# A change to a kernel

A Trainium2 kernel in Tile. Each change is traced through the code before it is run; then its result is given, and at the end why.

## The inputs

From the reference program:

~~~python
D_MODEL = 2048
BATCH = 1
SEQ = 256
DEPTH = 1
HEAD_DIM = 128
BRANCH_W = D_MODEL // 2
N_BRANCH = 3
NSA_HEADS = BRANCH_W // HEAD_DIM
NSA_KV_HEADS = NSA_HEADS // 4
NSA_GROUP = NSA_HEADS // NSA_KV_HEADS
CMP_BLOCK = 32
CMP_STRIDE = 16
SEL_BLOCK = 64
SEL_TOPK = 16
WINDOW = 512
Q_BLOCK = 128
SEL_QCHUNK = 16
SB_HEADS = BRANCH_W // HEAD_DIM
HG_DK = 128
HG_DV = 128
HG_HEADS = BRANCH_W // HG_DV
HG_CHUNK = 64
D_FF = 256 * ((8 * D_MODEL // 3 + 255) // 256)
CONV_W = 3
REL_BUCKETS = 32
REL_MAX_DIST = 128
EPS = 1e-6
NEG = -1e30
TINY = 1e-30
NSA_Q = NSA_HEADS * HEAD_DIM
NSA_KV = NSA_KV_HEADS * HEAD_DIM
NSA_GATE = 3 * NSA_HEADS
SB_W = SB_HEADS * HEAD_DIM
HG_KW = HG_HEADS * HG_DK
HG_VW = HG_HEADS * HG_DV
SPLIT_SIZES = (NSA_Q,) + (NSA_KV,) * 6 + (NSA_GATE,) + (SB_W,) * 3 + (HG_KW, HG_KW, HG_VW, HG_VW, N_BRANCH * D_MODEL)
IN_COLS = sum(SPLIT_SIZES)
N_HEADS = 4
BRANCH_WIDTH = N_HEADS * HEAD_DIM
N_BRANCHES = 4
DIFF_DIM = HEAD_DIM // 2
IDX_HEADS = 16
def setup_inputs(seed=0):
    out = dict(first_inputs(seed))
    for name, value in second_inputs(seed + 1).items():
        if name != "x":
            out[name + "_2"] = value
    return out
def setup_inputs(seed=0):
    import zlib
    import numpy as np
    out = dict(_drawn_inputs(seed))
    spreads = {}
    factors = {'norm_attn': 3.96,
     'nsa_q_gain': 8.0,
     'nsa_k_gain': 8.0,
     'cmp_pos': 8.0,
     'rel_bias': 7.347,
     'hg_norm_gain': 8.0,
     'norm_ffn': 4.158,
     'conv_b': 4.206,
     'diff_lq1_2': 64.0,
     'diff_lk1_2': 6.183,
     'diff_lq2_2': 42.048,
     'diff_lk2_2': 31.096,
     'diff_subln_w_2': 42.788,
     'norm_w_2': 3.713,
     'fox_b_f_2': 8.0}
    for name, (base, spread) in spreads.items():
        noise = np.random.default_rng([zlib.crc32(name.encode()), seed]).standard_normal(out[name].shape)
        drawn = base * np.exp(spread * noise) if base else spread * noise
        out[name] = jnp.asarray(drawn.astype(out[name].dtype))
    for name, factor in factors.items():
        out[name] = (out[name] * factor).astype(out[name].dtype)
    return out
~~~

## The kernel

This version passes the check below. Parts that the changes do not touch are left out, as marked.

~~~python
import math
import numpy as np
import concourse.bass as bass
import concourse.tile as tile
from concourse import mybir
F32 = mybir.dt.float32
F32R = mybir.dt.float32r
I32 = mybir.dt.int32
AF = mybir.ActivationFunctionType
ALU = mybir.AluOpType
AX = mybir.AxisListType
PSUM = bass.MemoryType.PSUM
T, D, P = 256, 2048, 128
KD = D // P
# ... lines 15 to 17 left out
NEG = -1e30
TINY = 1e-30
SCALE = 128.0 ** -0.5
SEGS = ((0, 128, 0), (128, 384, 1))
C1 = {"q": 0, "kc": 1024, "ks": 1536, "kw": 2048, "g": 2560, "qs": 2584, "ks_": 3608, "vs_": 4632,
      "qh": 5656, "fh": 6680, "ih": 7704, "gh": 8728, "gate": 9752}
C2 = {"z": 0, "gate": 2048, "dsa": 10240, "iq": 11776, "ik": 12800, "fox": 12880, "ff": 14416,
      "dif": 14420, "dil": 15956}
FFN_GROUPS = ((0, 12), (12, 12), (24, 12), (36, 8))
def _bucket(dist, max_dist):
    n = np.maximum(dist, 0)
    d = np.maximum(n, 1).astype(np.float32)
    big = 16 + (np.log(d / np.float32(16)) / np.float32(math.log(max_dist / 16)) * np.float32(16)).astype(np.int32)
    return np.where(n < 16, n, np.minimum(big, 31))
CST = {}
def constants():
    cols, at = [], 0
    def put(name, a):
        nonlocal at
        a = np.asarray(a, np.float32).reshape(P, -1)
        CST[name] = (at, a.shape[1])
        at += a.shape[1]
        cols.append(a)
    s, t = np.arange(P)[:, None], np.arange(P)[None, :]
    put("ident", s == t)
# ... lines 43 to 49 stand in the diff
    lev = []
    for h in (1, 2, 4, 8, 16, 32, 64):
        same = s // (2 * h) == t // (2 * h)
        lev.append(same & (s % (2 * h) < h) & (t % (2 * h) >= h))
    put("levels", np.stack(lev, 1))
    put("reset", np.broadcast_to((np.arange(T) % P != 0), (P, T)))
    sel = np.zeros((P, 4, P))
    for h in range(4):
        sel[h, h] = 1.0
# ... lines 59 to 65 stand in the diff
        hot[32, k * 384:(k + 1) * 384] = dist < 0
# ... lines 67 to 78 stand in the diff
    return c128, hot, aug
class Kern:
    def __init__(self, tc, a, taps=None):
# ... lines 82 to 87 left out
    def spawn(self, gen):
        self.bg.append(gen)
        return gen
# ... lines 91 to 102 left out
    def finish(self, *gens):
        while any(g in self.bg for g in gens):
            self.tick()
    def r4(self, shape, dt=F32, name="r4"):
        return self.p4.tile(shape, dt, name=name, tag="r4")
    def ps(self, shape, name="pa"):
        return self.pa.tile(shape, F32, name=name, tag="pa")
    def wk(self, shape, tag, dt=F32, bufs=None):
        return self.work.tile(shape, dt, name=tag, tag=tag, bufs=bufs)
    def small(self, n=8):
        return self.work.tile([P, n], F32, name="sm", tag="sm%d" % n, bufs=16)
    def act(self, out, in_, f, **kw):
        return self.nc.scalar.activation(out, in_, f, **kw)
    def split(self, H, L, src, scale=None):
        if scale is None:
            self.act(H, src, AF.Copy)
            self.nc.vector.tensor_tensor(L, src, H.bitcast(F32), op=ALU.subtract)
        else:
            self.act(H, src, AF.Copy, scale=scale)
            self.nc.vector.scalar_tensor_tensor(L, src, scale, H.bitcast(F32), op0=ALU.mult, op1=ALU.subtract)
    def logsig(self, y, x, t):
        self.act(t, x, AF.Abs)
        self.act(t, t, AF.Exp, scale=-1.0)
        self.act(t, t, AF.Ln, bias=1.0)
        self.nc.vector.scalar_tensor_tensor(y, x, 0.0, t, op0=ALU.min, op1=ALU.subtract)
    def sigmoid(self, y, x, t):
        self.logsig(y, x, t)
        self.act(y, y, AF.Exp)
    def rsqrt(self, out, ms, tmp, newton=True, eps=None):
        v = self.nc.vector
        eps = self.eps[:ms.shape[0]] if eps is None else eps
        self.act(out, ms, AF.Ln, bias=eps)
        self.act(out, out, AF.Exp, scale=-0.5)
        if newton:
            v.scalar_tensor_tensor(tmp, ms, EPS, out, op0=ALU.add, op1=ALU.mult)
            v.tensor_tensor(tmp, tmp, out, op=ALU.mult)
            v.tensor_scalar(tmp, tmp, -0.5, 1.5, op0=ALU.mult, op1=ALU.add)
            v.tensor_tensor(out, out, tmp, op=ALU.mult)
    def load_w(self, srcs, nk, width):
        raw = self.stg.tile([P, 4, 512], F32, name="raw", tag="raw", bufs=3)
# ... lines 143 to 145 left out
        H = self.stg.tile([P, 4, 512], F32R, name="wh", tag="wh", bufs=2)
        L = self.stg.tile([P, 4, 512], F32R, name="wl", tag="wl", bufs=2)
        self.split(H[:, :nk, :width], L[:, :nk, :width], raw[:, :nk, :width])
        return H, L
    def stream(self, srcs, nk, width, pieces, X, ticks=2):
        te = self.nc.tensor
        views = [(o, s.rearrange("(j p) n -> p j n", p=P)) for o, s in srcs]
        for q in range(0, nk, 4):
            m = min(4, nk - q)
            H, L = self.load_w([(o, s[:, q:q + m, :]) for o, s in views], m, width)
            for kind, off, n, out, tb, first, last in pieces:
                for j in range(m):
                    k = q + j
                    x = X(k)
                    st, sp = k == 0 and first, k == nk - 1 and last
# ... lines 161 to 172 left out
        return self.pstr.tile(shape, F32, name="st", tag="st")
    def chunk_b(self, src, nk, X, ev, ntile=4, ticks=2):
        tiles, pieces = [], []
        for i in range(0, ntile, 2):
            m = min(2, ntile - i)
            t = self.pst([P, 2, T])
            tiles.append((i, m, t))
            for u in range(m):
                pieces.append(("B", (i + u) * P, P, t[:, u, :], 0, u == 0, u == m - 1))
        self.stream([(0, src)], nk, ntile * P, pieces, X, ticks)
        for i, m, t in tiles:
            ev(i, t[:, :m, :])
    def chunk_a(self, src, nk, X, ev, width=512, ticks=2):
        tiles, pieces = [], []
        for tb in range(2):
            t = self.pst([P, 512])
            tiles.append((tb, t))
            pieces.append(("A", 0, width, t[:, :width], tb, True, True))
        self.stream([(0, src)], nk, width, pieces, X, ticks)
        for tb, t in tiles:
            ev(tb, t[:, :width])
    def ev_b(self, dst, mul=None):
        def ev(i, ps):
            m = ps.shape[1]
            rb = self.rstd_b[:, None, :].to_broadcast([P, m, T])
            if mul is None:
                self.nc.vector.tensor_tensor(dst[:, i:i + m, :], ps, rb, op=ALU.mult)
            else:
                self.nc.vector.scalar_tensor_tensor(dst[:, i:i + m, :], ps, mul, rb, op0=ALU.mult, op1=ALU.mult)
        return ev
    def ev_a(self, dst):
        def ev(tb, ps):
            self.act(dst[:, tb, :], ps, AF.Copy, scale=self.rstd_t[:, tb:tb + 1])
        return ev
    def setup(self, ctx):
        tc, nc, a = self.tc, self.nc, self.a
        E = ctx.enter_context
        self.cp = E(tc.tile_pool(name="const", bufs=1))
        self.stg = E(tc.tile_pool(name="stg", bufs=2))
        self.p4 = E(tc.tile_pool(name="p4", bufs=25))
        self.work = E(tc.tile_pool(name="work", bufs=2))
        self.pstr = E(tc.tile_pool(name="pstr", bufs=4, space=PSUM))
        self.pa = E(tc.tile_pool(name="pa", bufs=4, space=PSUM))
        self.dram = E(tc.tile_pool(name="dram", bufs=1, space=bass.MemoryType.DRAM))
        nc.scalar.preload_act_table_set("natural_log_exp_and_others")
        self.eps = self.cp.tile([P, 1], F32, name="eps")
# ... lines 219 to 255 stand in the diff
        nc.gpsimd.dma_start(out=rel[:32, 0:8], in_=a["rel_bias"])
        nc.gpsimd.dma_start(out=rel[:32, 8:20], in_=a["rel_bias_2"])
        nc.gpsimd.dma_start(out=rel[32:34, :], in_=a["aug"])
        self.vec = []
        for k, (c0, nh) in enumerate(((0, 8), (8, 12))):
            p1 = self.ps([P, 512])
            nc.tensor.matmul(p1[:nh, :384], lhsT=rel[:, c0:c0 + nh], rhs=hot[:, k * 384:(k + 1) * 384],
                             start=True, stop=True)
            vs = self.wk([P, 384], "pt", bufs=4)
            nc.vector.tensor_copy(vs[:nh], p1[:nh, :384])
# ... lines 266 to 286 stand in the diff
            src = a["conv_w"][0, j] if j < 3 else a["conv_b"][0]
            nc.gpsimd.dma_start(out=rw[:88, :], in_=src.rearrange("(j p) -> j p", p=P))
            pt = self.ps([P, 512])
            nc.tensor.transpose(pt[:, :88], rw[:88, :], self.ident[:88, :88])
            nc.vector.tensor_copy(self.cwt[:, j, :], pt[:, :88])
    def cst_tile(self, name, parts=P):
        at, w = CST[name]
        t = self.r4([P, w], name=name)
        self.nc.gpsimd.dma_start(out=t[:parts], in_=self.a["cst"][:parts, at:at + w])
        return t
    def load_bias(self, k, nh):
        v = self.vec[k]
        self.biases = []
        for h in range(0, nh, 4):
            b, r = self.r4([P, 4, T], name="bias"), self.r4([P, 4, T], name="biasr")
            src = bass.AP(tensor=v.tensor, offset=v.offset + h * 384, ap=[[1, P], [384, 4], [1, T]])
            self.nc.gpsimd.dma_start(out=r, in_=src)
            for i in range(0, 4, 2):
                pb = self.ps([P, 2, T])
                self.nc.tensor.matmul(pb.rearrange("p a t -> p (a t)"), lhsT=self.flip,
# ... lines 307 to 349 stand in the diff
        for i in range(3):
            nc.tensor.transpose(pt[:, i * P:(i + 1) * P], pr[:, i * P:(i + 1) * P], self.ident)
        o = self.wk([P, 384], "pt", bufs=4)
        self.act(o, pt[:, :384], AF.Copy)
# ... lines 354 to 358 left out
    def scores(self, q, k):
        te = self.nc.tensor
        s = self.ps([P, 512])
        te.matmul(s[:, 0:P], lhsT=q[:, 0:P], rhs=k[:, 0:P], start=True, stop=True)
        te.matmul(s[:, P:384], lhsT=q[:, P:T], rhs=k, start=True, stop=True)
        return s
# ... lines 365 to 367 left out
        for lo, hi, i in SEGS:
# ... lines 369 to 371 left out
        for lo, hi, i in SEGS:
# ... lines 373 to 379 left out
        for lo, hi, i in SEGS:
            self.nc.vector.tensor_scalar(e[:, lo:hi], e[:, lo:hi], c[:, i:i + 1], None, op0=ALU.mult)
    def head_norm(self, x, y, n, gains, newton=False):
        nc = self.nc
        for i in range(0, n, 2):
            sq = self.wk([P, 2, T], "sq", bufs=2)
            self.act(sq, x[:, i:i + 2, :], AF.Square)
            pm = self.ps([P, 512])
# ... lines 388 to 398 left out
    def nsa_prep(self, KC, NK):
        nc, v = self.nc, self.nc.vector
        gg = self.wk([P, 4], "gg", bufs=1)
# ... lines 402 to 405 left out
        for j in range(2):
            blk = self.r4([P, 32, 30], name="blk")
            pos = self.gcol["pos"] + 32 * j
            for g in range(2):
                for hf in range(2):
                    src = KC[:, 2 * j + g, hf * 16:hf * 16 + 240].rearrange("p (n l) -> p l n", l=16)
# ... lines 412 to 431 left out
            pt = self.ps([P, 512])
# ... lines 433 to 445 left out
            if j == 0:
                pk = self.ps([P, 512])
                nc.tensor.matmul(pk[:, :30], lhsT=w2, rhs=hj, start=True, stop=True)
                kc = self.wk([P, 30], "kc", bufs=1)
                sq = self.wk([P, 30], "kcs", bufs=1)
                v.tensor_copy(kc, pk[:, :30])
                self.act(sq, kc, AF.Square)
                yield
                pm = self.ps([P, 512])
# ... lines 455 to 462 stand in the diff
                    pk = self.ps([P, 4, P])
                    for h in range(4):
                        nc.tensor.matmul(pk[:, h, :], lhsT=hj[:, g * 4 + h, :], rhs=w2, start=True, stop=True)
                    self.act(self.vcmp[:, g * 4:g * 4 + 4, :], pk, AF.Copy)
            yield
    def nsa_group(self, g, Q, NK, V, G, O):
        nc, v = self.nc, self.nc.vector
# ... lines 470 to 484 stand in the diff
        v.tensor_scalar(m[:, 0, :], m[:, 0, :], -1e29, -1.0, op0=ALU.max, op1=ALU.mult)
        for tb in range(2):
            v.tensor_tensor(pc[:, tb, :, 0:15], pc[:, tb, :, 0:15], m8[0][:, tb, :, None].to_broadcast([P, 4, 15]), op=ALU.add)
        for tb in range(2):
            self.act(pc[:, tb, :, 0:15], pc[:, tb, :, 0:15], AF.Exp)
        v.tensor_reduce(m8[1], pcv, axis=AX.X, op=ALU.add)
        v.tensor_scalar(m[:, 1, :], m[:, 1, :], TINY, None, op0=ALU.max)
        v.reciprocal(m[:, 2, :], m[:, 1, :])
        gv = G.rearrange("p b (h c) -> p b h c", c=3)
        v.tensor_tensor(m8[2], m8[2], gv[:, :, g * 4:g * 4 + 4, 0], op=ALU.mult)
        for tb in range(2):
            v.tensor_tensor(pc[:, tb, :, 0:15], pc[:, tb, :, 0:15], m8[2][:, tb, :, None].to_broadcast([P, 4, 15]), op=ALU.mult)
        yield
        pt = self.ps([P, 512])
        for tb in range(2):
# ... lines 500 to 556 left out
    def hg_group(self, g, q, f, vi, go, O):
        nc, v = self.nc, self.nc.vector
        B = self.r4([P, 4, T], name="hb")
        K = self.r4([P, 4, T], name="hk")
        self.logsig(B, f, K)
        yield
        v.scalar_tensor_tensor(K, f, 0.0, K, op0=ALU.max, op1=ALU.add)
        self.act(K, K, AF.Exp, scale=-1.0)
# ... lines 565 to 568 left out
        self.logsig(go, go, self.r4([P, 4, T], name="lg"))
# ... lines 570 to 584 left out
        for li, hw in enumerate((1, 2, 4, 8, 16, 32, 64)):
            E = self.r4([P, 4, T], name="he")
            w = 2 * hw
            ev, bv, qv, kv = view(E, w), view(b, w), view(q, w), view(K, w)
# ... lines 589 to 609 left out
        E = self.r4([P, 4, T], name="he")
# ... lines 611 to 622 left out
        for h2 in range(0, 4, 2):
# ... lines 624 to 626 left out
            sq = self.wk([P, 2, T], "sq", bufs=2)
            self.act(sq, po, AF.Square)
            yield
            pm = self.ps([P, 2, T])
# ... lines 631 to 640 left out
    def qkv_b(self, w, c0, X, mul=None):
        t = self.r4([P, 4, T], name="qk")
        self.chunk_b(w[:, c0:c0 + 512], KD, X, self.ev_b(t, mul))
        return t
    def v_a(self, w, c0, X):
        t = self.r4([P, 2, 512], name="v")
        self.chunk_a(w[:, c0:c0 + 512], KD, X, self.ev_a(t))
        return t
    def o_tile(self, O, i):
# ... lines 650 to 666 stand in the diff
        o_hg, gens_hg = [None] * 4, []
        for g in range(2):
            f = self.qkv_b(w, C1["fh"] + g * 512, X)
            q = self.qkv_b(w, C1["qh"] + g * 512, X)
            vi = self.v_a(w, C1["ih"] + g * 512, X)
            go = self.qkv_b(w, C1["gh"] + g * 512, X)
            gens_hg.append(self.spawn(self.hg_group(g, q, f, vi, go, o_hg)))
        KC = self.r4([P, 4, T], name="kc")
        self.chunk_b(w[:, C1["kc"]:C1["kc"] + 512], KD, X, self.ev_b(KC))
        NK = self.r4([P, 4, T], name="nk")
        V = self.r4([P, 4, T], name="nv")
        for br, c0 in ((0, C1["ks"]), (1, C1["kw"])):
            pk, pv = self.pst([P, 2, T]), self.pst([P, 2, T])
# ... lines 680 to 685 left out
        prep = self.spawn(self.nsa_prep(KC, NK))
        G = self.wk([P, 2, 24], "ng", bufs=1)
        pg = self.pst([P, 2, 24])
        self.stream([(0, w[:, C1["g"]:C1["g"] + 24])], KD, 24, [("A", 0, 24, pg[:, tb, :], tb, tb == 0, tb == 1) for tb in range(2)], X)
        for tb in range(2):
            v.tensor_scalar(G[:, tb, :], pg[:, tb, :], self.rstd_t[:, tb:tb + 1], None, op0=ALU.mult)
        self.sigmoid(G, G, self.wk([P, 2, 24], "ngt", bufs=1))
        o_nsa, gens = [None] * 4, [prep]
        for g in range(2):
            Q = self.qkv_b(w, C1["q"] + g * 512, X)
# ... lines 696 to 702 stand in the diff
        self.strict = self.cst_tile("strict")
        for g in range(2):
            q = self.qkv_b(w, C1["qs"] + g * 512, X, SCALE)
            k = self.qkv_b(w, C1["ks_"] + g * 512, X)
            vv = self.v_a(w, C1["vs_"] + g * 512, X)
            gens_sb.append(self.spawn(self.sb_group(g, q, k, vv, o_sb)))
        self.finish(*gens)
# ... lines 710 to 749 stand in the diff
        def conv(u, y, ft):
            self.act(y, u, AF.Identity, scale=self.cwt[:, 2, ft:ft + 1], bias=self.cwt[:, 3, ft:ft + 1])
            v.scalar_tensor_tensor(y[:, 1:T], u[:, 0:T - 1], self.cwt[:, 1, ft:ft + 1], y[:, 1:T], op0=ALU.mult, op1=ALU.add)
            v.scalar_tensor_tensor(y[:, 2:T], u[:, 0:T - 2], self.cwt[:, 0, ft:ft + 1], y[:, 2:T], op0=ALU.mult, op1=ALU.add)
        def up(f0, nf):
            for c0 in range(f0, f0 + nf, 4):
                U = self.r4([P, 4, T], name="ug")
                S = self.r4([P, 4, T], name="sg")
                self.chunk_b(wu[:, c0 * P:c0 * P + 512], KD, X, self.ev_b(U))
# ... lines 759 to 762 left out
                self.chunk_b(wu[:, D_FF + c0 * P:D_FF + c0 * P + 512], KD, X, self.ev_b(U2))
                for u in range(4):
                    y = self.wk([P, T], "cv", bufs=2)
                    conv(U2[:, u, :], y, NFT + c0 + u)
                    v.tensor_tensor(S[:, u, :], S[:, u, :], y, op=ALU.mult)
                for u in range(0, 4, 2):
# ... lines 769 to 801 stand in the diff
        o = self.o_tile(Y, h // 2)
        self.split(o[:, h % 2, 0:T], o[:, h % 2, T:2 * T], t)
    def silu_gen(self, z):
        s = self.r4([P, 4, T], name="sz")
        self.sigmoid(s, z, s)
        self.nc.vector.tensor_tensor(z, z, s, op=ALU.mult)
    def dsa_index(self, IQ, ik, wi):
        nc, v = self.nc, self.nc.vector
# ... lines 810 to 821 stand in the diff
                    wc = wi[:, i, hd:hd + 1]
                    if hd == 0:
                        v.tensor_scalar(acc[:, l:hgh], r[:, l:hgh], wc, None, op0=ALU.mult)
                    else:
                        v.scalar_tensor_tensor(acc[:, l:hgh], r[:, l:hgh], wc, acc[:, l:hgh], op0=ALU.mult, op1=ALU.add)
            yield
        sc = self.r4([P, 384], name="sc")
        for l, hgh, i in SEGS:
            v.tensor_tensor(sc[:, l:hgh], acc[:, l:hgh], self.causal[:, P:T] if i == 0 else self.causal, op=ALU.add)
# ... lines 831 to 858 left out
    def fox_heads(self, q, k, vv, sz, Y, fT, cum_t):
# ... lines 860 to 862 left out
        for h2 in range(0, 4, 2):
            pb = self.ps([P, 2, T])
# ... lines 865 to 888 left out
    def diff_heads(self, q, k, vv, sz, Y, lm):
        nc, v = self.nc, self.nc.vector
        self.silu_gen(sz)
# ... lines 892 to 902 stand in the diff
                s, e = es[c]
                rs.append(self.softmax_h(s, 4 + h, e))
# ... lines 905 to 910 left out
            for lo, hi, i in SEGS:
                v.scalar_tensor_tensor(e0[:, lo:hi], e1[:, lo:hi], c1[:, i:i + 1], e0[:, lo:hi], op0=ALU.mult, op1=ALU.add)
# ... lines 913 to 917 left out
            sq = self.wk([P, 2, T], "sq", bufs=2)[:, 0, :]
            self.act(sq, po[:, :T], AF.Square)
            yield
            pm = self.ps([P, 512])
# ... lines 922 to 927 left out
    def dil_heads(self, q, k, vv, sz, Y):
        self.silu_gen(sz)
        for h in range(4):
            s = self.scores(q[:, h, :], k[:, h, :])
# ... lines 932 to 937 left out
            yield
            po = self.ps([P, 512])
# ... lines 940 to 960 stand in the diff
        nc.gpsimd.affine_select(out=self.causal, in_=self.causal, pattern=[[-1, T]], base=P, channel_multiplier=1,
                                compare_op=ALU.is_ge, fill=NEG)
        lam = self.wk([P, 4, 64], "lam", bufs=1)
        for i, nm in enumerate(("diff_lq1_2", "diff_lk1_2", "diff_lq2_2", "diff_lk2_2")):
            nc.gpsimd.dma_start(out=lam[:, i, :], in_=a[nm].to_broadcast([P, 64]))
        l4 = self.small()
        for i in range(2):
            v.tensor_tensor(lam[:, 2 * i, :], lam[:, 2 * i, :], lam[:, 2 * i + 1, :], op=ALU.mult)
            v.tensor_reduce(l4[:, i:i + 1], lam[:, 2 * i, :], axis=AX.X, op=ALU.add)
        self.act(l4[:, 2:4], l4[:, 0:2], AF.Exp)
        nlam = self.cp.tile([P, 1], F32, name="nlam")
        v.tensor_tensor(nlam, l4[:, 3:4], l4[:, 2:3], op=ALU.subtract)
        v.tensor_scalar(nlam, nlam, -0.2, None, op0=ALU.add)
        lm = self.cp.tile([P, 4], F32, name="lm")
# ... lines 975 to 979 left out
        v.tensor_scalar(lm[:, 3:4], lm[:, 3:4], EPS, TINY, op0=ALU.mult, op1=ALU.max)
        self.sub8 = self.cp.tile([P, 1], F32, name="sub8")
# ... lines 982 to 990 stand in the diff
        c0 = C2["ik"]
# ... lines 992 to 998 stand in the diff
        v.tensor_tensor(f0, pf[:4, 0, :], self.rstd_b[:4, :], op=ALU.mult)
        v.tensor_scalar(f0, f0, fb, None, op0=ALU.add)
        self.logsig(f0, f0, f1)
        v.tensor_tensor_scan(f1, self.ones[:4, :T], f0, 0.0, ALU.mult, ALU.add)
        pct = self.ps([P, 512])
        for tb in range(2):
            nc.tensor.transpose(pct[:, tb * 4:tb * 4 + 4], f1[:, tb * P:(tb + 1) * P], self.ident[:4, :4])
        cum_t = self.wk([P, 8], "cumt", bufs=1)
        v.tensor_copy(cum_t, pct[:, :8])
# ... lines 1008 to 1021 stand in the diff
            Ys.append(Y)
            if nm == "dsa":
                self.finish(idx)
                g = self.dsa_heads(q, k, vv, sz, Y)
            elif nm == "fox":
                g = self.fox_heads(q, k, vv, sz, Y, f1, cum_t)
            elif nm == "dif":
                g = self.diff_heads(q, k, vv, sz, Y, lm)
            else:
                g = self.dil_heads(q, k, vv, sz, Y)
            gens.append(self.spawn(g))
# ... lines 1033 to 1072 stand in the diff
        "diff_subln_w_2", "w_branch_2", "w_out_2", "rel_bias_2", "final_norm_w_2"]
def kernel(**inputs):
    import concourse.bacc as bacc
    from concourse.bass_utils import run_bass_kernel_spmd
    nc = bacc.Bacc("TRN2", target_bir_lowering=False, num_devices=1)
    c128, hot, aug = constants()
    arrays = {n: np.ascontiguousarray(inputs[n]) for n in _INS}
    arrays.update(cst=c128.astype(np.float32), hot=hot, aug=aug)
    aps = {n: nc.dram_tensor("in_" + n, arr.shape, mybir.dt.from_np(arr.dtype), kind="ExternalInput").ap()
# ... lines 1082 to 1087 left out
~~~

## The check

Each version is built for the chip and then run in the instruction-level simulator with its race detector on. The run must end, and the outputs must be finite and agree with the reference within bounds. A version can fail by a data race, a semaphore race, a deadlock, NaN or inf, wrong values, a read of memory that it has not written, or a refusal by the build. The simulator fills memory that was never written with NaN and refuses most reads of bytes that still belong to an earlier tile. Tile gives a tile its slot at its first write; tiles of one tag take their slots in the order in which the code first writes them, while other ready work may be reordered; a deadlock over slots is found when the kernel is built.

## Change 1, to the kernel above

~~~diff
--- before.py
+++ after.py
@@ -43,7 +43,6 @@
     put("flip", s + t == P - 1)
     put("ones", np.ones((P, T)))
     put("mean", np.full((P, P), 1.0 / P))
-    put("meand", np.full((P, P), 1.0 / D))
     tq = np.arange(P)[:, None]
     strict = np.concatenate([np.arange(P)[None, :] < tq, np.arange(T)[None, :] < tq + P], 1)
     put("strict", np.where(strict, 0.0, NEG))
@@ -59,7 +58,7 @@
     put("sel", sel)
     c128 = np.concatenate(cols, 1)
     dist = 255 - np.arange(384)
-    hot = np.zeros((34, 384 * 2 + 15 * T), np.float32)
+    hot = np.zeros((34, 768), np.float32)
     for k, md in ((0, 128), (1, 2048)):
         b = _bucket(dist, md)
         hot[b, k * 384 + np.arange(384)] = 1.0
@@ -67,12 +66,6 @@
     mult = (dist <= 128).astype(int) + (dist % 4 == 0) + (dist % 16 == 0)
     lm = np.where(mult > 0, np.log(np.maximum(mult, 1)), NEG)
     hot[33, 384:768] = np.where(dist >= 0, lm, 0.0)
-    dc = np.arange(T)[None, :] - np.arange(15)[:, None] * 16 - 31
-    hc = np.zeros((34, 15, T), np.float32)
-    b = _bucket(dc, 128)
-    hc[b, np.arange(15)[:, None], np.arange(T)[None, :]] = 1.0
-    hc[32] = dc < 0
-    hot[:, 768:] = hc.reshape(34, -1)
     aug = np.zeros((2, 20), np.float32)
     aug[0] = NEG
     aug[1, 16:20] = 1.0
@@ -219,37 +212,43 @@
         nc.vector.memset(self.eps, EPS)
         self.rstd_b = self.cp.tile([P, T], F32, name="rstd_b")
         self.rstd_t = self.cp.tile([P, 2], F32, name="rstd_t")
-        xn = [[self.r4([P, 1024], name="xn") for _ in range(2)] for _ in range(2)]
-        for tb in range(2):
-            for hf in range(2):
-                nc.sync.dma_start(out=xn[tb][hf], in_=a["x"][0, tb * P:(tb + 1) * P, hf * 1024:(hf + 1) * 1024])
+        cw = CST["strict"][0]
+        self.cst = self.cp.tile([P, cw], F32, name="cst")
+        nc.scalar.dma_start(out=self.cst[:, :P], in_=a["cst"][:, :P])
+        rows0 = self.wk([P, P], "rows", bufs=2)
+        nc.scalar.dma_start(out=rows0[:KD, :], in_=a["norm_attn"][0].rearrange("(j p) -> j p", p=P))
+        xc = self.load_x(nc.sync)
+        nc.gpsimd.dma_start(out=self.cst[:, P:cw], in_=a["cst"][:, P:cw])
+        def c(name):
+            at, w = CST[name]
+            return self.cst[:, at:at + w]
+        self.ident, self.flip, self.ones, self.mean = c("ident"), c("flip"), c("ones"), c("mean")
+        self.gcol = {"na": 0}
         rows = self.wk([P, P], "rows", bufs=2)
         r = 0
-        self.gcol = {}
-        for name, src in (("na", a["norm_attn"][0].rearrange("(j p) -> j p", p=P)),
-                          ("nf", a["norm_ffn"][0].rearrange("(j p) -> j p", p=P)),
+        for name, src in (("nf", a["norm_ffn"][0].rearrange("(j p) -> j p", p=P)),
                           ("n2", a["norm_w_2"][0].rearrange("(j p) -> j p", p=P)),
                           ("qg", a["nsa_q_gain"]), ("kg", a["nsa_k_gain"][0]),
                           ("hg", a["hg_norm_gain"]), ("sub", a["diff_subln_w_2"]),
                           ("pos", a["cmp_pos"][0].rearrange("j l d -> (j l) d"))):
             n = src.shape[0]
             nc.gpsimd.dma_start(out=rows[r:r + n, :], in_=src)
-            self.gcol[name] = r
+            self.gcol[name] = KD + r
             r += n
-        nrow = r
-        cw = CST["strict"][0]
-        self.cst = self.cp.tile([P, cw], F32, name="cst")
-        nc.gpsimd.dma_start(out=self.cst, in_=a["cst"][:, :cw])
-        def c(name):
-            at, w = CST[name]
-            return self.cst[:, at:at + w]
-        self.flip = c("flip")
-        self.ident, self.ones, self.mean, self.meand = c("ident"), c("ones"), c("mean"), c("meand")
-        pt = self.ps([P, 512])
-        nc.tensor.transpose(pt[:, :nrow], rows[:nrow, :], self.ident[:nrow, :nrow])
-        self.gains = self.cp.tile([P, nrow], F32, name="gains")
-        nc.vector.tensor_copy(self.gains, pt[:, :nrow])
-        self.h = self.norm_start(xn)
+        self.gains = self.cp.tile([P, KD + r], F32, name="gains")
+        for rw, n, at in ((rows0, KD, 0), (rows, r, KD)):
+            pt = self.ps([P, 512])
+            nc.tensor.transpose(pt[:, :n], rw[:n, :], self.ident[:n, :n])
+            nc.vector.tensor_copy(self.gains[:, at:at + n], pt[:, :n])
+            if at == 0:
+                h = [None] * 8
+                for i in range(4):
+                    self.operand(xc[i], i, "na", h)
+                self.h = lambda k: h[k // 2][:, k % 2, :]
+        ss = self.small()
+        for i in range(4):
+            self.squares(xc[i], ss, i)
+        self.stats(ss)
         hot = self.r4([34, 768], name="hot")
         nc.gpsimd.dma_start(out=hot, in_=a["hot"][:, :768])
         rel = self.cp.tile([34, 20], F32, name="rel")
@@ -266,21 +265,9 @@
             vd = self.dram.tile([nh, 384], F32, name="vec%d" % k)
             nc.gpsimd.dma_start(out=vd, in_=vs[:nh])
             self.vec.append(vd)
-        self.load_bias(0, 8)
+        self.spawn(self.load_bias(0, 8))
         self.levels = self.cst_tile("levels")[:, :].rearrange("p (l t) -> p l t", l=7).bitcast(I32)
         self.reset = self.cst_tile("reset")
-        self.biasc = self.cp.tile([P, 2, 8, 15], F32, name="biasc")
-        pc = self.ps([P, 2, 15, 8])
-        for part in range(4):
-            n0 = part * 4
-            n1 = min(15, n0 + 4)
-            hc = self.r4([34, 4, T], name="hc")
-            nc.gpsimd.dma_start(out=hc[:, :n1 - n0], in_=a["hot"][:, 768 + n0 * T:768 + n1 * T].rearrange("b (n t) -> b n t", t=T))
-            for n in range(n0, n1):
-                for tb in range(2):
-                    nc.tensor.matmul(pc[:, tb, n, :], lhsT=hc[:, n - n0, tb * P:(tb + 1) * P], rhs=rel[:, 0:8],
-                                     start=True, stop=True)
-        nc.vector.tensor_copy(self.biasc, pc.rearrange("p b n h -> p b h n"))
         self.cwt = self.cp.tile([P, 4, 88], F32, name="cwt")
         for j in range(4):
             rw = self.wk([P, P], "rows", bufs=2)
@@ -307,43 +294,49 @@
                                       rhs=r[:, i:i + 2, :].rearrange("p a t -> p (a t)"), start=True, stop=True)
                 self.act(b[:, i:i + 2, :], pb, AF.Copy)
             self.biases.append(b)
+            yield
     def bias(self, h):
         return self.biases[h // 4][:, h % 4, :]
     def gain(self, name, k):
         return self.gains[:, self.gcol[name] + k:self.gcol[name] + k + 1]
-    def norm_start(self, xn):
+    def load_x(self, eng):
+        x = []
+        for i in range(4):
+            t = self.r4([P, 2, 512], name="xc")
+            eng.dma_start(out=t, in_=self.a["x"][0, :, i * 512:i * 512 + 512].rearrange("(b p) n -> p b n", p=P))
+            x.append(t)
+        return x
+    def operand(self, xc, c, gname, h):
         nc = self.nc
-        ss = self.small(4)
+        for i in range(0, 4, 2):
+            pt = self.ps([P, 2, T])
+            for u in range(2):
+                for tb in range(2):
+                    nc.tensor.transpose(pt[:, u, tb * P:(tb + 1) * P], xc[:, tb, (i + u) * P:(i + u + 1) * P], self.ident)
+            t = self.r4([P, 2, 512], F32R, name="h")
+            k = c * 4 + i
+            h[k // 2] = t
+            if gname is None:
+                self.split(t[:, :, 0:T], t[:, :, T:2 * T], pt)
+            else:
+                for u in range(2):
+                    self.split(t[:, u, 0:T], t[:, u, T:2 * T], pt[:, u, :], self.gain(gname, k + u))
+    def squares(self, xc, ss, c):
         for tb in range(2):
-            for hf in range(2):
-                j = self.r4([P, 1024], name="junk")
-                self.act(j, xn[tb][hf], AF.Square, accum_out=ss[:, tb * 2 + hf:tb * 2 + hf + 1])
-        self.xd = self.dram.tile([P, KD, T], F32, name="xd")
-        h = [self.r4([P, 2, 512], F32R, name="h") for _ in range(8)]
-        for k4 in range(0, KD, 4):
-            xt = self.r4([P, 4, T], name="xt")
-            for k2 in range(k4, k4 + 4, 2):
-                pt = self.ps([P, 2, T])
-                for u in range(2):
-                    k = k2 + u
-                    for tb in range(2):
-                        nc.tensor.transpose(pt[:, u, tb * P:(tb + 1) * P],
-                                            xn[tb][k // 8][:, (k % 8) * P:(k % 8 + 1) * P], self.ident)
-                for u in range(2):
-                    k = k2 + u
-                    self.split(h[k // 2][:, u, 0:T], h[k // 2][:, u, T:2 * T], pt[:, u, :], self.gain("na", k))
-                self.act(xt[:, k2 - k4:k2 - k4 + 2, :], pt, AF.Copy)
-            nc.gpsimd.dma_start(out=self.xd[:, k4:k4 + 4, :], in_=xt)
+            j = self.wk([P, 2, T], "sq", bufs=2)
+            self.act(j.rearrange("p a t -> p (a t)"), xc[:, tb, :], AF.Square, accum_out=ss[:, tb * 4 + c:tb * 4 + c + 1])
+    def row_rstd(self, out, ss):
         ms = self.small(2)
-        nc.vector.tensor_reduce(ms, ss.rearrange("p (a b) -> p a b", a=2), axis=AX.X, op=ALU.add)
-        nc.vector.tensor_scalar(ms, ms, 1.0 / D, None, op0=ALU.mult)
-        self.rsqrt(self.rstd_t, ms, self.small(2))
+        self.nc.vector.tensor_reduce(ms, ss.rearrange("p (b c) -> p b c", b=2), axis=AX.X, op=ALU.add)
+        self.nc.vector.tensor_scalar(ms, ms, 1.0 / D, None, op0=ALU.mult)
+        self.rsqrt(out, ms, self.small(2))
+    def stats(self, ss):
+        self.row_rstd(self.rstd_t, ss)
         pb = self.ps([P, 512])
         for tb in range(2):
-            nc.tensor.matmul(pb[:, tb * P:(tb + 1) * P], lhsT=self.rstd_t[:, tb:tb + 1].to_broadcast([P, P]),
-                             rhs=self.ident, start=True, stop=True)
-        nc.vector.tensor_copy(self.rstd_b, pb[:, :T])
-        return lambda k: h[k // 2][:, k % 2, :]
+            self.nc.tensor.matmul(pb[:, tb * P:(tb + 1) * P], lhsT=self.rstd_t[:, tb:tb + 1].to_broadcast([P, P]),
+                                  rhs=self.ident, start=True, stop=True)
+        self.nc.vector.tensor_copy(self.rstd_b, pb[:, :T])
     def transposed(self, pr, cols=384):
         nc = self.nc
         pt = self.ps([P, 512])
@@ -455,8 +448,11 @@
                 nc.tensor.matmul(pm[:, :30], lhsT=self.mean, rhs=sq, start=True, stop=True)
                 r = self.wk([P, 30], "kcr", bufs=1)
                 self.rsqrt(r, pm[:, :30], sq)
-                v.scalar_tensor_tensor(kc, kc, gg[:, 0:1], r, op0=ALU.mult, op1=ALU.mult)
-                self.kcmp = kc
+                self.kcmp = self.wk([P, 2, P], "kcp", bufs=1)
+                v.memset(self.kcmp, 0.0)
+                for g in range(2):
+                    v.scalar_tensor_tensor(self.kcmp[:, g, 0:15], kc[:, g * 15:g * 15 + 15], gg[:, 0:1],
+                                           r[:, g * 15:g * 15 + 15], op0=ALU.mult, op1=ALU.mult)
             else:
                 self.vcmp = self.r4([P, 8, P], name="vcmp")
                 for g in range(2):
@@ -470,15 +466,16 @@
         yield from self.head_norm(Q, Q, 4, lambda i: None)
         pc = self.wk([P, 2, 4, 32], "pc", bufs=2)
         v.memset(pc, 0.0)
-        sc = self.ps([P, 2, 4, 32])
-        for tb in range(2):
-            for h in range(4):
-                nc.tensor.matmul(sc[:, tb, h, 0:15], lhsT=Q[:, h, tb * P:(tb + 1) * P],
-                                 rhs=self.kcmp[:, g * 15:g * 15 + 15], start=True, stop=True)
-        yield
+        v.memset(pc[:, 0, :, 7:15], NEG)
         pcv = pc[:, :, :, 0:15]
         for tb in range(2):
-            v.tensor_tensor(pc[:, tb, :, 0:15], sc[:, tb, :, 0:15], self.biasc[:, tb, g * 4:g * 4 + 4, :], op=ALU.add)
+            sc = self.ps([P, 4, P])
+            for h in range(4):
+                nc.tensor.matmul(sc[:, h, :], lhsT=Q[:, h, tb * P:(tb + 1) * P], rhs=self.kcmp[:, g, :],
+                                 start=True, stop=True)
+            n, b0 = (15, 31) if tb else (7, P + 31)
+            v.tensor_tensor(pc[:, tb, :, 0:n], sc[:, :, 0:n], self.biases[g][:, :, b0:T:16], op=ALU.add)
+        yield
         m = self.wk([P, 3, 8], "m24", bufs=2)
         m8 = [m[:, i, :].rearrange("p (b h) -> p b h", b=2) for i in range(3)]
         v.tensor_reduce(m8[0], pcv, axis=AX.X, op=ALU.max)
@@ -650,17 +647,6 @@
         if O[i] is None:
             O[i] = self.r4([P, 2, 512], F32R, name="o")
         return O[i]
-    def new_x(self, dst, ps, old, k2, gname, h, pm):
-        nc, v = self.nc, self.nc.vector
-        v.tensor_tensor(dst, ps, old, op=ALU.add)
-        sq = self.wk([P, 2, T], "sq", bufs=2)
-        self.act(sq, dst, AF.Square)
-        h[k2 // 2] = self.r4([P, 2, 512], F32R, name="h")
-        for u in range(2):
-            self.split(h[k2 // 2][:, u, 0:T], h[k2 // 2][:, u, T:2 * T], dst[:, u, :], self.gain(gname, k2 + u))
-        for u in range(2):
-            nc.tensor.matmul(pm[:, :T], lhsT=self.meand, rhs=sq[:, u, :], start=(k2 == 0 and u == 0),
-                             stop=(k2 == KD - 2 and u == 1))
     def block1(self):
         nc, v, a = self.nc, self.nc.vector, self.a
         w, X = a["w_in"][0], self.h
@@ -696,7 +682,7 @@
             if g == 0:
                 self.finish(prep)
             gens.append(self.spawn(self.nsa_group(g, Q, NK, V, G, o_nsa)))
-        wbr, st = a["w_branch"][0], {"m": [], "o": []}
+        wbr, st = a["w_branch"][0], {"m": [], "o": [None] * 8}
         self.finish(*gens_hg)
         self.branch(st, w, C1["gate"] + 2 * D, wbr[2], o_hg, X, True, False)
         o_sb, gens_sb = [None] * 4, []
@@ -710,40 +696,48 @@
         self.branch(st, w, C1["gate"], wbr[0], o_nsa, X, False, False)
         self.finish(*gens_sb)
         M = self.branch(st, w, C1["gate"] + D, wbr[1], o_sb, X, False, True)
-        xt = [self.r4([P, 4, T], name="xt") for _ in range(4)]
+        x = self.load_x(nc.sync)
+        return x, self.residual(a["w_out"][0], KD, M, x, "nf")
+    def residual(self, w, nk, X, x, gname):
+        h, ss = [None] * 8, self.small()
         for c in range(4):
-            nc.gpsimd.dma_start(out=xt[c], in_=self.xd[:, c * 4:c * 4 + 4, :])
-        h = [None] * 8
-        pm = self.ps([P, 512])
-        for c in range(4):
-            def ev(i, ps, c=c):
-                d = xt[c][:, i:i + 2, :]
-                self.new_x(d, ps, d, c * 4 + i, "nf", h, pm)
-            self.chunk_b(a["w_out"][0][:, c * 512:c * 512 + 512], KD, M, ev)
-        self.rsqrt(self.rstd_b, pm[:, :T], self.wk([P, T], "nt", bufs=1))
-        return xt, lambda k: h[k // 2][:, k % 2, :]
+            def ev(tb, ps, c=c):
+                d = x[c][:, tb, :]
+                self.nc.vector.tensor_tensor(d, ps, d, op=ALU.add)
+            self.chunk_a(w[:, c * 512:c * 512 + 512], nk, X, ev)
+            if gname:
+                self.operand(x[c], c, gname, h)
+                self.squares(x[c], ss, c)
+        if gname:
+            self.stats(ss)
+        return lambda k: h[k // 2][:, k % 2, :]
     def branch(self, st, w, gate0, wb, ob, X, first, last):
         v = self.nc.vector
         for c in range(4):
-            G = self.r4([P, 4, T], name="gate")
-            self.chunk_b(w[:, gate0 + c * 512:gate0 + c * 512 + 512], KD, X, self.ev_b(G))
-            self.sigmoid(G, G, self.r4([P, 4, T], name="gt"))
+            G, L = self.r4([P, 2, 512], name="gate"), self.r4([P, 2, 512], name="gl")
+            def evg(tb, ps):
+                r = self.rstd_t[:, tb:tb + 1]
+                self.act(L[:, tb, :], ps, AF.Abs, scale=r)
+                v.tensor_scalar(G[:, tb, :], ps, r, 0.0, op0=ALU.mult, op1=ALU.min)
+            self.chunk_a(w[:, gate0 + c * 512:gate0 + c * 512 + 512], KD, X, evg)
+            self.act(L, L, AF.Exp, scale=-1.0)
+            self.act(L, L, AF.Ln, bias=1.0)
+            v.tensor_tensor(G, G, L, op=ALU.subtract)
+            self.act(G, G, AF.Exp)
             if first:
-                st["m"].append(self.r4([P, 4, T], name="merged"))
+                st["m"].append(self.r4([P, 2, 512], name="merged"))
             M = st["m"][c]
-            def ev(i, ps):
+            def ev(tb, ps):
                 if first:
-                    v.tensor_tensor(M[:, i:i + 2, :], ps, G[:, i:i + 2, :], op=ALU.mult)
+                    v.tensor_tensor(M[:, tb, :], ps, G[:, tb, :], op=ALU.mult)
                     return
-                v.tensor_tensor(G[:, i:i + 2, :], ps, G[:, i:i + 2, :], op=ALU.mult)
-                v.tensor_tensor(M[:, i:i + 2, :], M[:, i:i + 2, :], G[:, i:i + 2, :], op=ALU.add)
-                if last:
-                    t = self.r4([P, 2, 512], F32R, name="mh")
-                    self.split(t[:, :, 0:T], t[:, :, T:2 * T], M[:, i:i + 2, :])
-                    st["o"].append(t)
-            self.chunk_b(wb[:, c * 512:c * 512 + 512], wb.shape[0] // P, lambda k: ob[k // 2][:, k % 2, :], ev)
+                v.tensor_tensor(G[:, tb, :], ps, G[:, tb, :], op=ALU.mult)
+                v.tensor_tensor(M[:, tb, :], M[:, tb, :], G[:, tb, :], op=ALU.add)
+            self.chunk_a(wb[:, c * 512:c * 512 + 512], wb.shape[0] // P, lambda k: ob[k // 2][:, k % 2, :], ev)
+            if last:
+                self.operand(M, c, None, st["o"])
         return lambda k: st["o"][k // 2][:, k % 2, :]
-    def ffn(self, xt, X):
+    def ffn(self, x, X):
         nc, v, a = self.nc, self.nc.vector, self.a
         wu, wd = a["w_up"][0], a["w_down"][0]
         gt = {}
@@ -769,33 +763,17 @@
                     t = self.r4([P, 2, 512], F32R, name="g")
                     self.split(t[:, :, 0:T], t[:, :, T:2 * T], S[:, u:u + 2, :])
                     gt[(c0 + u) // 2] = t
-        h = [None] * 8
-        pm = [None]
         def down(f0, nf, last):
-            if last:
-                pm[0] = self.ps([P, 512])
-            for c in range(4):
-                def ev(i, ps, c=c):
-                    d = xt[c][:, i:i + 2, :]
-                    if last:
-                        self.new_x(d, ps, d, c * 4 + i, "n2", h, pm[0])
-                    else:
-                        v.tensor_tensor(d, ps, d, op=ALU.add)
-                self.chunk_b(wd[f0 * P:(f0 + nf) * P, c * 512:c * 512 + 512], nf,
-                             lambda k: gt[(f0 + k) // 2][:, (f0 + k) % 2, :], ev)
+            return self.residual(wd[f0 * P:(f0 + nf) * P, :], nf, lambda k: gt[(f0 + k) // 2][:, (f0 + k) % 2, :], x,
+                                 "n2" if last else None)
+        b2 = self.spawn(self.load_bias(1, 12))
         for i, (f0, nf) in enumerate(FFN_GROUPS):
             up(f0, nf)
             if i:
                 down(*FFN_GROUPS[i - 1], False)
         nc.scalar.preload_act_table_set("natural_log_exp_and_others")
-        down(*FFN_GROUPS[-1], True)
-        self.rsqrt(self.rstd_b, pm[0][:, :T], self.wk([P, T], "nt", bufs=1))
-        pt = self.ps([P, 512])
-        for tb in range(2):
-            nc.tensor.matmul(pt[:, tb:tb + 1], lhsT=self.rstd_b[0:1, tb * P:(tb + 1) * P], rhs=self.ones[0:1, 0:1],
-                             start=True, stop=True)
-        v.tensor_copy(self.rstd_t, pt[:, :2])
-        return lambda k: h[k // 2][:, k % 2, :]
+        self.finish(b2)
+        return down(*FFN_GROUPS[-1], True)
     def y_out(self, po, sz, Y, h):
         t = self.wk([P, T], "yt", bufs=2)
         self.nc.vector.tensor_tensor(t, po, sz[:, h, :], op=ALU.mult)
@@ -810,12 +788,8 @@
         acc = self.r4([P, 384], name="acc")
         for m in range(8):
             for half in range(2):
-                lo = half * 64
                 hd = 2 * m + half
-                s = self.ps([P, 512])
-                qq, kk = IQ[m // 4][lo:lo + 64, m % 4, :], ik[lo:lo + 64, :]
-                nc.tensor.matmul(s[:, 0:P], lhsT=qq[:, 0:P], rhs=kk[:, 0:P], start=True, stop=True)
-                nc.tensor.matmul(s[:, P:384], lhsT=qq[:, P:T], rhs=kk, start=True, stop=True)
+                s = self.scores(IQ[m // 4][:, m % 4, :], ik[:, half, :])
                 r = self.wk([P, 384], "p", bufs=6)
                 self.act(r, s[:, :384], AF.Relu)
                 for l, hgh, i in SEGS:
@@ -892,11 +866,7 @@
         for h in range(4):
             es, rs = [], []
             for c in range(2):
-                lo = c * 64
-                s = self.ps([P, 512])
-                qq, kk = q[lo:lo + 64, h, :], k[lo:lo + 64, h, :]
-                nc.tensor.matmul(s[:, 0:P], lhsT=qq[:, 0:P], rhs=kk[:, 0:P], start=True, stop=True)
-                nc.tensor.matmul(s[:, P:384], lhsT=qq[:, P:T], rhs=kk, start=True, stop=True)
+                s = self.scores(q[:, h, :], k[c][:, h, :])
                 es.append((s, self.wk([P, 384], "p", bufs=6)))
             yield
             for c in range(2):
@@ -940,21 +910,9 @@
             self.pv(po, pT, vv[:, 0, h * P:(h + 1) * P], vv[:, 1, h * P:(h + 1) * P])
             self.y_out(po[:, :T], sz, Y, h)
             yield
-    def natural(self, xt, xd):
-        nc = self.nc
-        for c in range(4):
-            t = self.r4([P, 2, 512], name="xnat")
-            for tb in range(2):
-                pt = self.ps([P, 512])
-                for u in range(4):
-                    nc.tensor.transpose(pt[:, u * P:(u + 1) * P], xt[c][:, u, tb * P:(tb + 1) * P], self.ident)
-                self.act(t[:, tb, :], pt, AF.Copy)
-            nc.gpsimd.dma_start(out=xd[:, :, c * 512:c * 512 + 512].rearrange("b p n -> p b n"), in_=t)
-            yield
-    def block2(self, xt, X):
+    def block2(self, x, X):
         nc, v, a = self.nc, self.nc.vector, self.a
         w = a["w_in_2"][0]
-        self.load_bias(1, 12)
         self.sel = self.cst_tile("sel", 4)[:4, :].rearrange("p (h t) -> p h t", h=4)
         self.causal = self.cp.tile([P, T], F32, name="causal")
         v.memset(self.causal, 0.0)
@@ -982,9 +940,11 @@
         v.tensor_scalar(self.sub8, self.gain("sub", 0), 0.8, None, op0=ALU.mult)
         fb = self.cp.tile([4, 1], F32, name="fb")
         nc.gpsimd.dma_start(out=fb, in_=a["fox_b_f_2"].rearrange("a h -> h a"))
-        xd = self.dram.tile([2, P, D], F32, name="xnd")
-        self.spawn(self.natural(xt, xd))
-        ik = self.wk([P, T], "ik", bufs=1)
+        xd = [self.dram.tile([P, 2, 512], F32, name="xd%d" % i) for i in range(4)]
+        for i in range(4):
+            nc.gpsimd.dma_start(out=xd[i], in_=x[i])
+        ik = self.wk([P, 2, T], "ik", bufs=1)
+        nc.gpsimd.memset(ik, 0.0)
         wi = self.wk([P, 2, 16], "wi", bufs=1)
         fT = self.wk([4, 2, T], "ft", bufs=1)
         pk, pf, pw = self.pst([P, 2, T]), self.pst([P, 2, T]), self.pst([P, 2, 16])
@@ -992,7 +952,9 @@
         self.stream([(0, w[:, c0:c0 + 64]), (64, w[:, c0:c0 + 80]), (144, w[:, C2["ff"]:C2["ff"] + 4])], KD, 148,
                     [("B", 0, P, pk[:, 0, :], 0, True, True), ("B", 144, 4, pf[:4, 0, :], 0, True, True),
                      ("A", 128, 16, pw[:, 0, :], 0, True, False), ("A", 128, 16, pw[:, 1, :], 1, False, True)], X)
-        v.tensor_tensor(ik, pk[:, 0, :], self.rstd_b, op=ALU.mult)
+        for i in range(2):
+            hf = slice(i * 64, i * 64 + 64)
+            v.tensor_tensor(ik[hf, i, :], pk[hf, 0, :], self.rstd_b[hf, :], op=ALU.mult)
         for tb in range(2):
             v.tensor_scalar(wi[:, tb, :], pw[:, tb, :], self.rstd_t[:, tb:tb + 1], 1.0 / 32.0, op0=ALU.mult, op1=ALU.mult)
         f0, f1 = fT[:, 0, :], fT[:, 1, :]
@@ -1008,14 +970,25 @@
         IQ = [self.qkv_b(w, C2["iq"] + i * 512, X) for i in range(2)]
         idx = self.spawn(self.dsa_index(IQ, ik, wi))
         Ys, gens = [], []
-        wbr, st = a["w_branch_2"][0], {"m": [], "o": []}
+        wbr, st = a["w_branch_2"][0], {"m": [], "o": [None] * 8}
         def merge(b):
             self.finish(gens[b])
             return self.branch(st, w, C2["gate"] + b * D, wbr[b], Ys[b], X, b == 0, b == 3)
         for b, nm in enumerate(("dsa", "fox", "dif", "dil")):
             o = C2[nm]
             q = self.qkv_b(w, o, X, 0.125 if nm == "dif" else SCALE)
-            k = self.qkv_b(w, o + 512, X)
+            if nm == "dif":
+                k = [self.r4([P, 4, T], name="kz") for _ in range(2)]
+                for i in range(2):
+                    nc.gpsimd.memset(k[i], 0.0)
+                def ev(i, ps, k=k):
+                    for u in range(2):
+                        hf = slice(u * 64, u * 64 + 64)
+                        v.tensor_tensor(k[u][hf, i:i + 2, :], ps[hf], self.rstd_b[hf, None, :].to_broadcast([64, 2, T]),
+                                        op=ALU.mult)
+                self.chunk_b(w[:, o + 512:o + 1024], KD, X, ev)
+            else:
+                k = self.qkv_b(w, o + 512, X)
             vv = self.v_a(w, o + 1024, X)
             sz = self.qkv_b(w, C2["z"] + b * 512, X)
             Y = [None] * 2
@@ -1033,40 +1006,37 @@
             if b:
                 merge(b - 1)
         M = merge(3)
-        xn = [[self.r4([P, 1024], name="xn") for _ in range(2)] for _ in range(2)]
-        for tb in range(2):
-            for hf in range(2):
-                nc.gpsimd.dma_start(out=xn[tb][hf], in_=xd[tb, :, hf * 1024:(hf + 1) * 1024])
-        gb = [self.r4([P, 1024], name="gb") for _ in range(2)]
-        for i in range(2):
-            nc.gpsimd.dma_start(out=gb[i], in_=a["final_norm_w_2"][None, i * 1024:(i + 1) * 1024].to_broadcast([P, 1024]))
+        gb = []
+        for i in range(4):
+            x[i] = self.r4([P, 2, 512], name="xc")
+            nc.sync.dma_start(out=x[i], in_=xd[i])
+            if i % 2 == 0:
+                gb.append(self.r4([P, 1024], name="gb"))
+                nc.sync.dma_start(out=gb[-1], in_=a["final_norm_w_2"][None, i * 512:i * 512 + 1024].to_broadcast([P, 1024]))
         ss = self.small()
         for c in range(4):
             def ev(tb, ps, c=c):
-                d = xn[tb][c // 2][:, (c % 2) * 512:(c % 2) * 512 + 512]
+                d = x[c][:, tb, :]
                 v.tensor_tensor(d, ps, d, op=ALU.add)
-                j = self.r4([P, 1024], name="junk")
-                self.act(j[:, :512], d, AF.Square, accum_out=ss[:, tb * 4 + c:tb * 4 + c + 1])
+                j = self.wk([P, 2, T], "sq", bufs=2).rearrange("p a t -> p (a t)")
+                self.act(j, d, AF.Square, accum_out=ss[:, tb * 4 + c:tb * 4 + c + 1])
+                v.tensor_tensor(d, d, gb[c // 2][:, (c % 2) * 512:(c % 2) * 512 + 512], op=ALU.mult)
             self.chunk_a(a["w_out_2"][0][:, c * 512:c * 512 + 512], KD, M, ev)
-        ms = self.small(2)
         r = self.small(2)
-        for tb in range(2):
-            v.tensor_reduce(ms[:, tb:tb + 1], ss[:, tb * 4:tb * 4 + 4], axis=AX.X, op=ALU.add)
-        v.tensor_scalar(ms, ms, 1.0 / D, None, op0=ALU.mult)
-        self.rsqrt(r, ms, self.small(2))
-        for tb in range(2):
-            for hf in range(2):
-                d = xn[tb][hf]
-                v.scalar_tensor_tensor(d, d, r[:, tb:tb + 1], gb[hf], op0=ALU.mult, op1=ALU.mult)
-                nc.sync.dma_start(out=a["out"][0, tb * P:(tb + 1) * P, hf * 1024:(hf + 1) * 1024], in_=d)
+        self.row_rstd(r, ss)
+        for c in range(4):
+            self.act(x[c][:, 0, :], x[c][:, 0, :], AF.Copy, scale=r[:, 0:1])
+            v.tensor_scalar(x[c][:, 1, :], x[c][:, 1, :], r[:, 1:2], None, op0=ALU.mult)
+            (nc.sync if c % 2 else nc.scalar).dma_start(
+                out=a["out"][0, :, c * 512:c * 512 + 512].rearrange("(b p) n -> p b n", p=P), in_=x[c])
 def build(tc, a, taps=None):
     from contextlib import ExitStack
     with ExitStack() as ctx:
         K = Kern(tc, a, taps)
         K.setup(ctx)
-        xt, X = K.block1()
-        X = K.ffn(xt, X)
-        K.block2(xt, X)
+        x, X = K.block1()
+        X = K.ffn(x, X)
+        K.block2(x, X)
 _INS = ["x", "norm_attn", "w_in", "nsa_q_gain", "nsa_k_gain", "cmp_pos", "cmp_w1", "cmp_w2", "rel_bias",
         "hg_norm_gain", "w_branch", "w_out", "norm_ffn", "w_up", "conv_w", "conv_b", "w_down",
         "norm_w_2", "w_in_2", "fox_b_f_2", "diff_lq1_2", "diff_lk1_2", "diff_lq2_2", "diff_lk2_2",
~~~

### Trace

1. Hunks in order.
- constants: "meand" is dropped, and `hot` shrinks to 34x768.
- setup: `cst` is loaded in two DMAs, x goes through `load_x` (4 tiles, tag r4), `rows0` and `rows` have separate transposes, `operand`/`squares`/`stats` replace `norm_start`, `load_bias(0, 8)` is spawned, and `biasc` is gone.
- load_bias: gains a `yield` and is now a generator.
- nsa_prep and nsa_group: `kcmp` is zero-padded to [P,2,P]; the compressed bias comes from `self.biases[g]`.
- new_x is removed. block1 and ffn use `residual`, with x in natural layout. branch uses `chunk_a`.
- ffn: `b2 = self.spawn(self.load_bias(1, 12))` before the group loop, with `self.finish(b2)` before the last down.
- dsa_index and diff_heads: 128-partition operands with zeroed halves (`ik`, `k`).
- block2: x is spilled to `xd` and reloaded, and the final norm is reordered.

2. Setup gains. Is a column read before it is written? The first loop trip writes `gains[:, 0:16]` from `rows0[:16]`, and `operand(..., "na", h)` reads columns 0..15 with `gcol["na"]=0`. The other names start at KD=16, matching the copy to `at=KD`. `ident` is columns 0..127 of `cst`, covered by the first DMA, and the remainder is covered by `self.cst[:, P:cw]`. No later printed line names `meand`. Closed.

3. Operand layout. `xc[i]` is [token, tb, 512 columns]. For c=3, i=2, u=1 the slice is (3)*128:512, k=14, and `h[7]` takes chunks 14 and 15. The PSUM tile [P,2,T] holds 2*256*4 = 2048 bytes, one bank. The transposes are fp32 into disjoint columns, and nothing accumulates. `ss` columns are `tb*4+c`, eight in all, and all are written before `row_rstd` reduces them as (b c), b=2. Closed.

4. Compressed bias. `flip` makes the tile b[t,j] = vec[127-t+j], so its distance is 255-(127-t+j) = 128+t-j. For tb=1 the wanted distance is 128+t-16n-31, so j=16n+31: slice 31:256:16 gives 15 columns, the last being 255. For tb=0, j=159+16n gives 7 columns, the last 255. Blocks n>=7 end at 143 or later, past token 127, and `memset(pc[:, 0, :, 7:15], NEG)` masks them. A fully masked row has maximum -1e30, is clamped at -1e29, and its exponentials become 0; the sum is held at TINY. Values match.

5. Is `kcmp` complete? `v.memset(self.kcmp, 0.0)` precedes the two writes of columns 0..14, and `self.finish(prep)` runs before the first `nsa_group` is spawned. `sc` is [P,4,P], 2048 bytes. Each matmul has `start=True` and its own columns, with no later accumulation into them. Closed.

6. Zeroed halves. The stream loads the index key columns twice, at 0 and at 64, so `pk` partitions 0-63 and 64-127 hold the same 64 features. `ik[hf, i]` keeps half i, and the other half is zeroed by the memset. A 128-row contraction against IQ therefore equals the old 64-row one. In `dif`, `k[u]` keeps half u of each head likewise. The GpSimd memsets touch SBUF only. Closed.

7. Branch. `G = min(x*r, 0)` and `L = |x*r|` give log-sigmoid after Exp, Ln and subtract, and Exp then gives the sigmoid. r is the positive per-token rstd, which suits the natural layout. M is [P,2,512] and `operand(M, c, None, ...)` transposes it back. Closed.

8. Slots of tag r4 in ffn. `self.p4` has `bufs=25`. What is live in the passing code at the heaviest point? x (old `xt`) takes 4 and the input operand h takes 8. Group 0 leaves 12/2 = 6 tiles in `gt`. The loop calls `up(f0, nf)` for group 1 and only then `down(*FFN_GROUPS[i - 1], False)`. During `up(12, 12)` the trips are c0 = 12, 16, 20, each leaving two `g` tiles. At c0 = 20, before U: 4 + 8 + 6 + 4 = 22, leaving three slots for U, S and the second product. After that `up`, it is 4 + 8 + 12 = 24. The old kernel fits within 25.

9. What does the change add? Old block2 called `self.load_bias(1, 12)` after ffn. Now it is spawned before the loop. With nh=12 its loop runs for h = 0, 4, 8, and each trip writes one `r` (released after the flip matmuls) and one `b`, appended to `self.biases`. The heads of block 2 read all three b tiles, for example `softmax_h(s, 4 + h, e)` in `diff_heads`, so three slots are held until then.

10. When do those trips run? `stream` takes `ticks=2`, and spawned generators advance there. The ticking lines themselves are left out, but the `ticks` argument and the spawn-then-stream form of block1 show the purpose. No other generator is shown live at this point: block1 finished `gens_hg`, `gens` and `gens_sb`. In `up(0, 12)` each `chunk_b` has KD/4 = 4 weight loads, and there are six such chunks. Three yields are consumed far earlier than group 1, so the `finish(b2)` ahead of the last down comes too late to delay them.

11. Repeat the count with biases. At c0 = 12 of `up(12, 12)`: 4 + 8 + 6 + 3 = 21, plus U, S and perhaps one more, at most 24. At c0 = 16: 23, plus U and S makes 25, and a further tile has to wait until U is released. At c0 = 20, before any temporary: 4 + 8 + 6 + 4 + 3 = 25. The first write of U needs slot 26.

12. Can any holder be released first? The x tiles are read again by every `down` and after it. The h tiles are read by the remaining chunks of this `up` and by groups 2 and 3. The group 1 `g` tiles wait for their own down, and biases wait for block2. Only the six group 0 tiles could go, and their readers are the matmuls of `down(0, 12, False)`.

13. Could that down be scheduled ahead of U's write? Its `chunk_a` tiles have tag "st" with `bufs=4`, first written in code order after the two tiles of U's chunk and the two of U2's chunk. U's two tiles are released only by `ev_b(U)`, which is the write that waits for the r4 slot. U2's tiles also wait for their own eviction, behind U in the tag order. Down's first "st" tile thus waits on U, and U waits on down: a cycle. If down ran only after all of `up(12, 12)`, then even without temporaries 4 + 8 + 12 + 3 = 27 tiles would be held, above 25; and freeing temporaries early does not rescue it, since U at c0 = 20 still needs slot 26.

14. Remaining places. The end of block1 holds 8 merged operands, 4 x tiles and up to 8 new h, 20 in all, which fits. In the last down, h of the previous stage is free and 4 x + 4 g + 3 biases + 8 h = 19 fits. The spill to `xd` is followed by a reload through DRAM tiles, an order that the tile tracking covers.

15. Weighing. The numerics of the new bias slice, halves and layouts hold. The eager bias load pushes the r4 pool past its 25 slots in the second FFN group, on every schedule, as long as streams tick background work. The cycle over slots would be met at the build, before any value is computed. The residual doubt is the hidden tick code. The forecast is a deadlock.

Verdict before the run: it deadlocks (chance of passing: 10 in 100).

### Result

The version deadlocked.

~~~text
DeadlockException: Deadlock detected!
Tile g_11063 (needed by I-11064, InstActivation from kernel.py::108) is waiting for a slot of tag 'r4' of pool 'p4' (bufs=25); all of that tag's slots are held by bias_8672, bias_8681, bias_8744, g_10090, g_10093, g_10575, g_10578, g_11060, g_9120, g_9123, g_9605, g_9608, h_8137, h_8147, h_8285, h_8295, h_8433, h_8443, h_8581, h_8591, sg_10582, xc_7999, xc_8001, xc_8003, xc_8005.
Tile st_11552 (needed by I-11560, InstMatmult from kernel.py::161) is waiting for a slot of tag 'st' (without tag= or offset=, a tile's tag is its name) of pool 'pstr' (bufs=4); all of that tag's slots are held by st_11068, st_11069, st_11305, st_11306.
Tile wh_11616 (needed by I-11618, InstActivation from kernel.py::108) is waiting for a slot of tag 'wh' (without tag= or offset=, a tile's tag is its name) of pool 'stg' (bufs=2); all of that tag's slots are held by wh_11556, wh_11586.
Tile raw_11708 (needed by I-11709, InstDMACopy from kernel.py::138) is waiting for a slot of tag 'raw' (without tag= or offset=, a tile's tag is its name) of pool 'stg' (bufs=3); all of that tag's slots are held by raw_11614, raw_11648, raw_11678.
If the tiles on a line above must be live at the same time, raise bufs= for their tag or give some of them another tag.
  line 1054, in kernel: with tile.TileContext(nc) as tc:
~~~

## Trying a fix

Step 11 found the early-bias overflow; the message places it one trip sooner. `bias` holds 3 of the 25 `r4` slots, beside 4 `xc`, 8 `h`, 9 `g` and `sg_10582`. `g_11063`, the second `g` of `c0 = 16`, needs the 26th, and its own split must read `sg_10582` first.

~~~diff
--- before.py
+++ after.py
@@ -767,5 +767,4 @@
             return self.residual(wd[f0 * P:(f0 + nf) * P, :], nf, lambda k: gt[(f0 + k) // 2][:, (f0 + k) % 2, :], x,
                                  "n2" if last else None)
-        b2 = self.spawn(self.load_bias(1, 12))
         for i, (f0, nf) in enumerate(FFN_GROUPS):
             up(f0, nf)
@@ -773,4 +772,5 @@
                 down(*FFN_GROUPS[i - 1], False)
         nc.scalar.preload_act_table_set("natural_log_exp_and_others")
+        b2 = self.spawn(self.load_bias(1, 12))
         self.finish(b2)
         return down(*FFN_GROUPS[-1], True)
~~~

The bias tiles are now first written after every `up`. The heaviest `up` is back to its old count, and the last `down` holds at most 4 x, 4 g, 3 bias and 8 new h, which is 19 of 25. The risk is block 2, where `dif` keeps two `kz` tiles instead of one key tile beside the gate temporaries, near 25 or 26, though the background heads should release theirs. Errors in values behind the deadlock are also possible. Chance of passing: 80 in 100.

The patched version passed the check.

The run confirms that the pool fits once the bias tiles follow the loop; the patched version was not run on a chip. It cures the fault by removing three long-held tiles from every `up`. It gives up ticking the bias load through the FFN streams, since `self.finish(b2)` now follows the spawn at once. The pass also met the forecast's doubt about block 2, without measuring its peak.

## Why change 1 failed

A tile that stays live past a loop takes one slot from every trip of it, and `up(f0, nf)` runs before the previous group's `down`, so two groups' products are held together. The limit comes from the code's `bufs=25`. Before the change, `self.load_bias(1, 12)` stood in block 2, after the FFN. The second `up` then peaked at 22 + 3 = 25 with c0 = 20, exactly full.

On a chip. The build stops while the instructions are being ordered, so no program exists and nothing reaches a chip.

The trace in hindsight. Steps 9 to 13 decided it: three early biases over a pool already nearly full, with group 0's down behind the second `up`. The cause is right, the place one trip late.

Step 11 goes wrong at c0 = 16, where "a further tile has to wait until U is released" lets the trip finish. It counted U, S and a further product, but not the two `g` tiles written while S is live: 23 holders plus S and two `g` tiles make 26. Its sum of 25 for c0 = 20 adds up, but the U of that trip never gets its turn. Step 13 likewise takes the write of U as the one that blocks, where the message names a `g` tile.

Step 10 rested on the left-out tick lines; the three bias tiles among the holders settle that doubt. The total of 27 in step 13 recounts correctly. Step 14's 19 for the last down fits the pool, and the patched version passed with the bias load directly before that down.

To carry over. When a change moves a long-lived load ahead of a loop that shares its slot tag, recount the pool at the end of every trip, including outputs first written while their source tile is still live.
